# A change to a kernel

A Trainium2 kernel in Tile for eight cores. Each change is traced through the code before it is run; then its result is given, and at the end why.

## The inputs

From the reference program:

~~~python
D_MODEL = 1024
BATCH = 1
SEQ = 512
DEPTH = 2
N_A = DEPTH // 2
N_B = DEPTH - N_A
CONV_WIDTH = 31
N_HEADS = 8
HEAD_DIM = 64
V_DIM = 2 * HEAD_DIM
QK_WIDTH = 2 * N_HEADS * HEAD_DIM
V_WIDTH = N_HEADS * V_DIM
N_BUCKETS = 32
MAX_DISTANCE = 128
Q_BLOCK = 128
N_EXPERTS = 16
N_GROUPS = 4
EXPERTS_PER_GROUP = N_EXPERTS // N_GROUPS
TOP_K = 2
D_EXPERT = 512
ALPHA = (2.0 * DEPTH) ** 0.25
BETA = (8.0 * DEPTH) ** -0.25
LN_EPS = 1e-5
kernel_name = "yoco_conformer_diffattn_grouped_moe"
_drawn_inputs = setup_float32
def setup_float32(seed: int = 0) -> dict:
    key = jax.random.key(0)
    ks = jax.random.split(key, 32)
    nrm = jax.random.normal
    D, f32 = D_MODEL, jnp.float32
    w_kv_k = nrm(ks[9], (D, QK_WIDTH), f32) * D ** -0.5
    w_kv_v = nrm(ks[10], (D, V_WIDTH), f32) * D ** -0.5 * BETA
    return {
        "x": nrm(ks[0], (BATCH, SEQ, D), f32),
        "a_w_pw1": nrm(ks[1], (N_A, D, 2 * D), f32) * D ** -0.5,
        "a_b_pw1": 0.02 * nrm(ks[2], (N_A, 2 * D), f32),
        "a_w_dw": nrm(ks[3], (N_A, CONV_WIDTH, D), f32) * CONV_WIDTH ** -0.5,
        "a_b_dw": 0.02 * nrm(ks[4], (N_A, D), f32),
        "a_ln_g": 1.0 + 0.02 * nrm(ks[5], (N_A, D), f32),
        "a_ln_b": 0.02 * nrm(ks[6], (N_A, D), f32),
        "a_w_pw2": nrm(ks[7], (N_A, D, D), f32) * D ** -0.5 * BETA,
        "a_b_pw2": 0.02 * nrm(ks[8], (N_A, D), f32),
        "w_kv": jnp.concatenate([w_kv_k, w_kv_v], axis=1),
        "b_w_q": nrm(ks[11], (N_B, D, QK_WIDTH), f32) * D ** -0.5,
        "b_lambda": 0.1 * nrm(ks[12], (N_B, 4, HEAD_DIM), f32),
        "b_subln_g": 1.0 + 0.02 * nrm(ks[13], (N_B, V_DIM), f32),
        "b_w_o": nrm(ks[14], (N_B, V_WIDTH, D), f32) * V_WIDTH ** -0.5 * BETA,
        "rel_bias": 0.5 * nrm(ks[15], (N_BUCKETS, N_HEADS), f32),
        "ln_mix_g": 1.0 + 0.02 * nrm(ks[16], (DEPTH, D), f32),
        "ln_mix_b": 0.02 * nrm(ks[17], (DEPTH, D), f32),
        "ln_ffn_g": 1.0 + 0.02 * nrm(ks[18], (DEPTH, D), f32),
        "ln_ffn_b": 0.02 * nrm(ks[19], (DEPTH, D), f32),
        "router_w": nrm(ks[20], (D, N_EXPERTS), f32) * D ** -0.5,
        "router_bias": 0.01 * nrm(ks[21], (N_EXPERTS,), f32),
        "moe_w_gate": nrm(ks[22], (DEPTH, N_EXPERTS, D, D_EXPERT), f32) * D ** -0.5,
        "moe_w_up": nrm(ks[23], (DEPTH, N_EXPERTS, D, D_EXPERT), f32) * D ** -0.5,
        "moe_w_down": nrm(ks[24], (DEPTH, N_EXPERTS, D_EXPERT, D), f32) * D_EXPERT ** -0.5 * BETA,
    }
def setup_float32(seed=0):
    import zlib
    import numpy as np
    out = dict(_drawn_inputs(seed))
    spreads = {}
    factors = {'a_b_pw1': 3.638, 'b_subln_g': 4.482}
    for name, (base, spread) in spreads.items():
        noise = np.random.default_rng([zlib.crc32(name.encode()), seed]).standard_normal(out[name].shape)
        drawn = base * np.exp(spread * noise) if base else spread * noise
        out[name] = __import__('jax').numpy.asarray(drawn.astype(out[name].dtype))
    for name, factor in factors.items():
        out[name] = (out[name] * factor).astype(out[name].dtype)
    return out
def setup_inputs():
    return {k: jnp.asarray(v).astype(jnp.bfloat16) for k, v in setup_float32(0).items()}
~~~

## The kernel

This version passes the check below. Parts that the changes do not touch are left out, as marked.

~~~python
import math
import numpy as np
import ml_dtypes
from concourse import mybir
import concourse.bass as bass
BF = mybir.dt.bfloat16
F32 = mybir.dt.float32
I32 = mybir.dt.int32
ALU = mybir.AluOpType
ACTF = mybir.ActivationFunctionType
AX = mybir.AxisListType
ENG = mybir.EngineType
GROUPS = [list(range(8))]
EPS = 1e-5
ALPHA = 4.0 ** 0.25
LAM_INIT = 0.8 - 0.6 * math.exp(-0.3)
CW = 31
def input_shard_spec():
    c8 = ("core_a", "core_b", "hbm")
    return {
        "a_w_dw": (None, None, c8),
        "a_b_dw": (None, c8),
        "moe_w_gate": (None, c8, None, None),
        "moe_w_up": (None, c8, None, None),
        "moe_w_down": (None, c8, None, None),
    }
def _bucket(n):
    n = np.maximum(n, 0)
    nf = np.maximum(n, 1).astype(np.float32)
    large = 16 + (np.log(nf / np.float32(16)) / np.float32(math.log(8.0)) * np.float32(16)).astype(np.int32)
    large = np.minimum(large, 31)
    return np.where(n < 16, n, large)
def _consts():
    p = np.arange(128)
    ident = np.eye(128, dtype=np.float32)
    flip = ident[:, ::-1].copy()
    iota = np.tile(p[None, :], (128, 1)).astype(np.float32)
    tri = np.zeros((128, 128), np.float32)
    for t in range(128):
        for k in range(64):
            if k < t % 64:
                tri[k, t] = 1.0
            elif k == t % 64:
                tri[k, t] = -512.0
    oh = np.zeros((128, 384), np.float32)
    rel = 255 - np.arange(384)
    b = _bucket(rel)
    for j in range(384):
        if rel[j] >= 0:
            oh[b[j], j] += 1.0
            oh[31, j] -= 1.0
    id2 = (p[:, None] % 64 == np.arange(64)[None, :]).astype(np.float32)
    cb = np.concatenate([ident, id2, flip, iota, tri, oh], axis=1).astype(ml_dtypes.bfloat16)
    mp = (p[:, None] % 64 == p[None, :] % 64).astype(np.float32) / -1024.0
    j = np.arange(4)[None, :]
    e = np.arange(4)[:, None]
    ntie = np.where(j < e, -1e-30, np.where(j > e, 0.0, 1e-30)).astype(np.float32).reshape(1, 16)
    cf = np.concatenate([ident, mp, np.tile(ntie, (128, 1))], axis=1).astype(np.float32)
    return cb, cf
def kernel(tc, ins, outs):
    nc = tc.nc
    PE, DVE, ACT, POOL, SP = nc.tensor, nc.vector, nc.scalar, nc.gpsimd, nc.sync
    cb_np, cf_np = _consts()
    cb_d = nc.inline_tensor(cb_np, name="const_bf")
    cf_d = nc.inline_tensor(cf_np, name="const_f32")
    rv_d = nc.dram_tensor("rvec_scratch", [1, 384], BF)
    with tc.sbuf_pool(name="w", bufs=1) as wp, tc.sbuf_pool(name="a", bufs=1) as ap, \
            tc.sbuf_pool(name="t", bufs=2) as tp, tc.psum_pool(name="ps", bufs=7) as pp, tc.psum_pool(name="pj", bufs=1) as pj, \
            tc.manual_schedule(engines={ENG.PE, ENG.Activation, ENG.DVE, ENG.SP}):
        def bank(dt=F32):
            return pp.tile([128, 512 if dt == F32 else 1024], dt, tag="ps", name="ps")
        def coll(*parts, **kw):
            with tc.collective(replica_groups=GROUPS, shared_outs=[o for o, _ in parts], sems=len(parts)) as cc:
                incs = [cc.remote_dma_broadcast_einops(o, i, remote_sem=recv, **kw) for recv, (o, i) in zip(cc.sems, parts)]
                for recv, inc, (o, _) in zip(cc.sems, incs, parts):
                    cc.wait_inc(recv, inc, acquire=[o])
        def after(dma, ins):
            tc.add_manual_dep(dma.ins, ins.ins.name, mybir.DependencyInfo(mybir.DependencyClass.Sync, mybir.DependencyReason.DATA),
                              reason="bulk load stays behind the exchange")
        def rsqrt(out, v, n, fill=()):
            fill = iter(fill)
            va = tp.tile([128, n], F32, name="rq_a")
            vb = tp.tile([128, n], F32, name="rq_b")
            t = tp.tile([128, n], F32, name="rq_t")
            DVE.tensor_scalar(out.bitcast(I32), v.bitcast(I32), -0.5, float(0x5F1FFFF9), ALU.mult, ALU.add)
            DVE.tensor_scalar(va[:], v, -0.703952253, None, ALU.mult)
# ... lines 87 to 96 left out
        cb = wp.tile([128, 960], BF, name="cb")
        cf = wp.tile([128, 272], F32, name="cf")
# ... lines 99 to 104 left out
        rows = wp.tile([64, 128], BF, name="rows")
        rows2 = wp.tile([48, 128], BF, name="rows2")
        junk = wp.tile([128, 512], BF, name="junk")
        wpa = wp.tile([128, 8, 128], BF, tag="wq", name="wpa")
        wpg = wp.tile([128, 8, 128], BF, tag="wk", name="wpg")
        xT = wp.tile([128, 8, 512], BF, tag="x8", name="xT")
        NR = 32 + 2 + 1
# ... lines 112 to 123 left out
        actw = wp.tile([128, 1], F32, name="actw")
# ... lines 125 to 127 left out
        wp2 = wp.tile([128, 8, 1024], BF, tag="wbig", name="wp2")
        w2v = ins["a_w_pw2"][0, :, :].rearrange("(k p) c -> p k c", p=128)
        for q in range(2):
            SP.dma_start(out=wp2[:, q * 4:(q + 1) * 4, :], in_=w2v[:, q * 4:(q + 1) * 4, :])
        pid = SP.partition_id()
        for i, nm in enumerate(("ln_mix_g", "ln_mix_b")):
            SP.dma_start(out=rows2[i * 16:(i + 1) * 16, :], in_=ins[nm][:, :].rearrange("l (k p) -> (l k) p", k=8))
# ... lines 135 to 137 left out
        xh = wp.tile([128, 512], BF, name="xh")
        for h in range(2):
            SP.dma_start(out=xh[h * 64:(h + 1) * 64, :], in_=ins["x"][0, bass.ds(pid * 64, 64), h * 512:(h + 1) * 512])
        def bvec(src, name, dep=None):
            t = wp.tile([128, 512], BF, name=name)
            for h in range(2):
                d = SP.dma_start(out=t[h * 64:(h + 1) * 64, :], in_=src[h * 512:(h + 1) * 512].unsqueeze(0).broadcast_to((64, 512)))
                if dep is not None:
                    after(d, dep)
            return t
        wrb = wp.tile([128, 8, 16], BF, name="wrb")
# ... lines 149 to 151 left out
        def lnvec(nm, l, dep=None):
            lnw[nm, l] = (bvec(ins[nm + "_g"][l, :], f"{nm}g{l}", dep), bvec(ins[nm + "_b"][l, :], f"{nm}b{l}", dep))
        rbb = wp.tile([64, 16], BF, name="rbb")
        relb = wp.tile([32, 1], BF, name="relb")
        lamt = wp.tile([128, 4, 64], BF, name="lamt")
        sgb = wp.tile([128, 128], BF, name="sgb")
        def early_loads(dep):
            lnvec("ln_mix", 0, dep)
            after(SP.dma_start(out=rbb[:], in_=ins["router_bias"][:].unsqueeze(0).broadcast_to((64, 16))), dep)
        def side_loads():
            SP.dma_start(out=relb[:], in_=ins["rel_bias"][:, bass.ds(pid, 1)])
            SP.dma_start(out=lamt[:].rearrange("p a b -> p (a b)"), in_=ins["b_lambda"][0, :, :].rearrange("a b -> (a b)").unsqueeze(0).broadcast_to((128, 256)))
            SP.dma_start(out=sgb[:], in_=ins["b_subln_g"][0, :].unsqueeze(0).broadcast_to((128, 128)))
        mw = {}
        def moe_load(l, e, which, dep=None, halves=(0, 1)):
            for nm in which:
                key = {"g": "moe_w_gate", "u": "moe_w_up", "d": "moe_w_down"}[nm]
                if (l, e, nm) not in mw:
                    mw[l, e, nm] = wp.tile([128, 4, 1024] if nm == "d" else [128, 8, 512], BF, tag=f"w{nm}{e}", name=f"w{nm}")
                t = mw[l, e, nm]
                for q in halves:
                    n = t.shape[1] // 2
                    d = SP.dma_start(out=t[:, q * n:(q + 1) * n, :],
                                     in_=ins[key][l, e, :, :].rearrange("(k p) c -> p k c", p=128)[:, q * n:(q + 1) * n, :])
                    if dep is not None:
                        after(d, dep)
        onesm = wp.tile([128, 128], BF, name="onesm")
        DVE.memset(onesm[:], 1.0 / 1024.0)
        ones1 = wp.tile([64, 128], BF, name="ones1")
        DVE.memset(ones1[:], 1.0)
        c8t = wp.tile([64, 128], BF, name="c8t")
        DVE.memset(c8t[:], 8.0)
        onesf = wp.tile([128, 64], F32, name="onesf")
        POOL.memset(onesf[:], 1.0)
        jps = pj.tile([128, 512], F32, name="jps")
        def warm(n):
            for _ in range(n):
                PE.matmul(jps[:], junk[:, 0:128], junk[:], start=True, stop=True)
        warm(11)
        cv = wp.tile([128, NR], F32, name="cv")
        hb = wp.tile([128, 33], F32, name="hb")
        dg = ap.tile([128, 2, 16, 64], BF, tag="Pm", name="dg")
# ... lines 194 to 208 left out
        G = [wp.tile([128, 32 + 512], BF, name=f"G{g}") for g in range(2)]
        for g in range(2):
            POOL.memset(G[g][:, 0:32], 0.0)
        def pw1(hf, w):
            p = bank()
            for k in range(8):
                PE.matmul(p[:, 0:256], w[:, k, :], xT[:, k, hf * 256:(hf + 1) * 256], start=k == 0, stop=k == 7)
            return p
# ... lines 217 to 221 left out
        for hf in range(2):
            pg, pa = pgs_[hf], pas_[hf]
            th = tp.tile([128, 256], F32, name="th")
            ACT.activation(th[:], pg[:, 0:256], ACTF.Tanh, bias=hb[:, 32:33], scale=0.5)
            aa = tp.tile([128, 256], F32, name="aa")
            ACT.activation(aa[:], pa[:, 0:256], ACTF.Identity, bias=ba)
            o = 32 + hf * 256
            lo, hi = slice(0, 64), slice(64, 128)
# ... lines 230 to 233 left out
        hc = ap.tile([128, 512], BF, name="hc")
# ... lines 235 to 243 left out
        wrf = wp.tile([128, 8, 16], F32, name="wrf")
# ... lines 245 to 247 left out
        gbc = wp.tile([128, 48], F32, name="gbc")
        DVE.tensor_copy(gbc[:], prw[:, 0:48])
        gw = wp.tile([128, 4, 8, 16], F32, name="gw")
        gws = wp.tile([128, 64], F32, name="gws")
        uc = wp.tile([64, 64], F32, name="uc")
        def router_gain():
            for i in range(4):
                POOL.tensor_tensor(gw[:, i], wrf[:], gbc[:, i * 8:(i + 1) * 8].unsqueeze(2).broadcast_to((128, 8, 16)), ALU.mult)
            DVE.tensor_reduce(gws[:].rearrange("p (i e) -> p i e", i=4), gw[:].rearrange("p i k e -> p i e k"), AX.X, ALU.add)
        def router_rows():
            puc = bank()
            PE.matmul(puc[0:64, 0:64], onesf[:], gws[:], start=True, stop=True)
            DVE.tensor_copy(uc[:], puc[0:64, 0:64])
        hr = ap.tile([128, 8, 64], BF, name="hr")
        with tc.issue_after(gcopy.ins):
            coll((hr[:], hc[:].rearrange("p (s f) -> p s f", s=8)), rearrange="R p S f -> S p R f")
        hsq = ap.tile([128, 8, 64], BF, name="hsq")
        hsq_i = DVE.tensor_tensor(hsq[:], hr[:], hr[:], ALU.mult)
# ... lines 266 to 276 left out
        msq = ap.tile([128, 64], F32, name="msq")
        ACT.activation(msq[:], pst[:, 0:64], ACTF.Square)
        mv = ap.tile([128, 64], F32, name="mvc")
        DVE.tensor_copy(mv[:], pst[:, 0:64])
        z = ap.tile([128, 8, 64], F32, tag="x3", name="z")
# ... lines 282 to 285 left out
        nv = ap.tile([128, 64], F32, name="nvc")
        DVE.scalar_tensor_tensor(nv[:], pst[:, 64:128], EPS, msq[:], ALU.add, ALU.subtract)
        rsd = ap.tile([128, 64], F32, name="rsd")
        rsqrt(rsd[:], nv[:], 64)
        zt = ap.tile([128, 8, 64], F32, tag="x2", name="zt")
        hn = ap.tile([128, 8, 64], BF, name="hn")
# ... lines 292 to 299 left out
        res1 = ap.tile([128, 512], F32, tag="res1", name="res1")
        DVE.scalar_tensor_tensor(res1[:], xh[:], ALPHA, bp2[:], ALU.mult, ALU.add)
        with tc.issue_after(zi.ins):
            router_gain()
        def proj_h(src, w):
            ps = bank()
            for k in range(8):
                for h in range(2):
                    PE.matmul(ps[h * 64:(h + 1) * 64, :], src[:, k, :], w[:, k, h * 512:(h + 1) * 512], start=k == 0, stop=k == 7)
            return [ps[:, 0:256], ps[:, 256:512]]
        def ln_h(pc, psc, resid, rsc, gb, name, router=None, heat=0):
            y = tp.tile([128, 512], F32, name="y")
            st = tp.tile([128, 4], F32, name="st")
            sq = tp.tile([128, 512], BF, name="sq")
            for c in range(2):
                cs = slice(c * 256, (c + 1) * 256)
                if rsc is None:
                    DVE.scalar_tensor_tensor(y[:, cs], pc[c], psc, resid[:, cs], ALU.mult, ALU.add, accum_out=st[:, 2 * c:2 * c + 1])
                else:
                    DVE.scalar_tensor_tensor(y[:, cs], resid[:, cs], rsc, pc[c], ALU.mult, ALU.add, accum_out=st[:, 2 * c:2 * c + 1])
                ACT.activation(sq[:, cs], y[:, cs], ACTF.Square, accum_out=st[:, 2 * c + 1:2 * c + 2])
            if router == 0:
                router_rows()
            if router is not None:
                ptr = bank()
                for j in range(4):
                    PE.transpose(ptr[:, j * 128:(j + 1) * 128], y[:, j * 128:(j + 1) * 128], identf)
                xtf = ap.tile([128, 4, 128], F32, tag="res1", name="xtf")
                ACT.copy(xtf[:].rearrange("p a b -> p (a b)"), ptr[:])
            p2 = bank()
            for c in range(2):
                PE.matmul(p2[:, 0:2], mpair, st[:, 2 * c:2 * c + 2], start=c == 0, stop=c == 1)
            t = tp.tile([128, 512], F32, name="lt")
            nm = tp.tile([128, 1], F32, name="lnm")
            ms = tp.tile([128, 1], F32, name="lms")
            var = tp.tile([128, 1], F32, name="var")
            rs = tp.tile([128, 1], F32, name="rs")
            DVE.tensor_copy(nm[:], p2[:, 0:1])
            DVE.tensor_scalar(ms[:], p2[:, 0:1], p2[:, 0:1], EPS, ALU.mult, ALU.subtract)
            DVE.scalar_tensor_tensor(var[:], p2[:, 1:2], -1.0, ms[:], ALU.mult, ALU.subtract)
            for c in range(2 if router is not None else 1):
                cs = slice(c * 256, (c + 1) * 256)
                ACT.activation(t[:, cs], y[:, cs], ACTF.Identity, bias=nm[:])
                POOL.tensor_tensor(t[:, cs], t[:, cs], gb[0][:, cs], ALU.mult)
            def piece(a):
                return lambda: DVE.scalar_tensor_tensor(t[:, a:a + 86], y[:, a:a + 86], nm[:], gb[0][:, a:a + 86], ALU.add, ALU.mult)
            rsqrt(rs[:], var[:], 1, [piece(a) for a in (256, 341, 426)] if router is None else ())
            if heat:
                warm(heat)
            nl = None
            if router is not None:
                pl = bank()
                for k in range(8):
                    h, j = divmod(k, 4)
                    PE.matmul(pl[0:64, 0:16], xtf[:, j, h * 64:(h + 1) * 64], gw[:, router, k, :], start=k == 0, stop=k == 7)
                warm(19)
                nl = tp.tile([64, 16], F32, name="nl")
                DVE.scalar_tensor_tensor(nl[:], uc[:, router * 16:(router + 1) * 16], nm[0:64, :], pl[0:64, 0:16], ALU.mult, ALU.add)
                DVE.scalar_tensor_tensor(nl[:], nl[:], rs[0:64, :], uc[:, (router + 2) * 16:(router + 3) * 16], ALU.mult, ALU.add)
            xb = ap.tile([128, 512], BF, tag="xb", name="xb")
            for c in range(2):
                DVE.scalar_tensor_tensor(xb[:, c * 256:(c + 1) * 256], t[:, c * 256:(c + 1) * 256], rs[:], gb[1][:, c * 256:(c + 1) * 256], ALU.mult, ALU.add)
            def fp32():
                x = ap.tile([128, 512], F32, tag=name, name=name)
                DVE.scalar_tensor_tensor(x[:], t[:], rs[:], gb[1][:], ALU.mult, ALU.add)
                return x
            return xb, fp32, nl
        def late_loads(dep):
            wqv = ins["b_w_q"][0, :, :].rearrange("(k p) c -> p k c", p=128)
            wkv = ins["w_kv"][:, :].rearrange("(k p) c -> p k c", p=128)
            L["wo"] = wp.tile([128, 8, 1024], BF, tag="wbig", name="wo")
            for n in ("wq", "wk", "wv"):
                L[n] = wp.tile([128, 8, 128], BF, tag=n, name=n)
            L["lnf0"] = lnvec("ln_ffn", 0)
            for s in range(2):
                after(SP.dma_start(out=L["wq"][:, :, s * 64:(s + 1) * 64], in_=wqv[:, :, bass.ds(pid * 64 + s * 512, 64)]), dep)
                after(SP.dma_start(out=L["wk"][:, :, s * 64:(s + 1) * 64], in_=wkv[:, :, bass.ds(pid * 64 + s * 512, 64)]), dep)
            after(SP.dma_start(out=L["wv"][:], in_=wkv[:, :, bass.ds(pid * 128 + 1024, 128)]), dep)
            for q in range(2):
                after(SP.dma_start(out=L["wo"][:, q * 4:(q + 1) * 4, :],
# ... lines 380 to 382 left out
        L = {}
        A = {}
        def attn_prep():
            prv = bank()
            PE.matmul(prv[0:1, 0:384], relb[:], oh, start=True, stop=True)
            rvec = wp.tile([1, 384], BF, name="rvec")
# ... lines 389 to 391 left out
            bt = [wp.tile([128, 128], BF, name=f"bt{i}") for i in range(2)]
# ... lines 393 to 395 left out
            sel2 = wp.tile([2, 2, 128], BF, name="sel2")
            for s in range(2):
                DVE.tensor_copy(sel2[:, s, :], ident[0:2, s:s + 1].broadcast_to((2, 128)))
            lp = wp.tile([128, 2, 64], F32, name="lp")
            l4 = lamt[:].rearrange("p (a b) f -> p a b f", b=2)
            DVE.tensor_tensor(lp[:], l4[:, :, 0, :], l4[:, :, 1, :], ALU.mult)
            ls = wp.tile([128, 2], F32, name="ls")
            DVE.tensor_reduce(ls[:], lp[:], AX.X, ALU.add)
            ACT.activation(ls[:], ls[:], ACTF.Exp)
            lam = wp.tile([128, 1], F32, name="lam")
            DVE.tensor_tensor(lam[:], ls[:, 0:1], ls[:, 1:2], ALU.subtract)
            DVE.tensor_scalar(lam[:], lam[:], LAM_INIT, None, ALU.add)
            sg = wp.tile([128, 128], F32, name="sg")
            DVE.tensor_scalar(sg[:], sgb[:], 1.0 - LAM_INIT, None, ALU.mult)
            A.update(bt=bt, sel2=sel2, lam=lam, sg=sg)
        def moe(xb, fp32, nl, l):
            xg = wp.tile([128, 8, 512], BF, tag="x8", name="xg")
            gsnd = ap.tile([64, 8, 2], F32, name=f"gsnd{l}")
            grcv = ap.tile([64, 8, 2], F32, name=f"grcv{l}")
            with tc.collective(replica_groups=GROUPS, shared_outs=[xg[:, :, 0:256], xg[:, :, 256:512], grcv[:]], sems=3) as cc:
                *xsem, gsem = cc.sems
                xinc = [cc.remote_dma_broadcast_einops(xg[:, :, c * 256:(c + 1) * 256], xb[:, c * 256:(c + 1) * 256], remote_sem=xsem[c], repeat="R p f -> S p R f")
                        for c in range(2)]
                ex = tp.tile([64, 16], F32, name="ex")
                ACT.activation(ex[:], nl[:], ACTF.Exp, scale=-1.0)
                DVE.tensor_scalar(ex[:], ex[:], 1.0, None, ALU.add)
                aff = tp.tile([64, 16], F32, name="aff")
                DVE.reciprocal(aff[:], ex[:])
                sel = tp.tile([64, 16], F32, name="sel")
                DVE.tensor_tensor(sel[:], aff[:], rbb[:], ALU.add)
                s4 = sel[:].rearrange("p (g e) -> p g e", g=4)
                dd = tp.tile([64, 4, 4, 4], F32, name="dd")
                DVE.tensor_tensor(dd[:], s4.unsqueeze(2).broadcast_to((64, 4, 4, 4)), s4.unsqueeze(3).broadcast_to((64, 4, 4, 4)), ALU.subtract)
                nt = ntie[0:64, :].rearrange("p (e j) -> p e j", e=4)
                DVE.tensor_tensor(dd[:], dd[:], nt.unsqueeze(1).broadcast_to((64, 4, 4, 4)), ALU.is_gt)
                rank = tp.tile([64, 16], F32, name="rank")
                DVE.tensor_reduce(rank[:].rearrange("p (g e) -> p g e", g=4), dd[:], AX.X, ALU.add)
                s2 = tp.tile([64, 16], F32, name="s2")
                DVE.scalar_tensor_tensor(s2[:], rank[:], 1.5, sel[:], ALU.is_lt, ALU.mult)
                gsc = tp.tile([64, 4], F32, name="gsc")
                DVE.tensor_reduce(gsc[:], s2[:].rearrange("p (g e) -> p g e", g=4), AX.X, ALU.add)
                gd = tp.tile([64, 4, 4], F32, name="gd")
                DVE.tensor_tensor(gd[:], gsc[:].unsqueeze(1).broadcast_to((64, 4, 4)), gsc[:].unsqueeze(2).broadcast_to((64, 4, 4)), ALU.subtract)
                DVE.tensor_tensor(gd[:], gd[:], nt, ALU.is_gt)
                gr = tp.tile([64, 4], F32, name="gr")
                DVE.tensor_reduce(gr[:], gd[:], AX.X, ALU.add)
                afs = tp.tile([64, 16], F32, name="afs")
                DVE.scalar_tensor_tensor(afs[:], rank[:], 1.5, aff[:], ALU.is_lt, ALU.mult)
                g0 = tp.tile([64, 16], F32, name="g0")
                gs = tp.tile([64, 1], F32, name="gs")
                DVE.scalar_tensor_tensor(g0[:].rearrange("p (g e) -> p g e", g=4), gr[:].unsqueeze(2).broadcast_to((64, 4, 4)), 0.5,
                                         afs[:].rearrange("p (g e) -> p g e", g=4), ALU.is_lt, ALU.mult, accum_out=gs[:])
                DVE.reciprocal(gs[:], gs[:])
                DVE.tensor_scalar(gsnd[:].rearrange("p s e -> p (s e)"), g0[:], gs[:], None, ALU.mult)
                ginc = cc.remote_dma_broadcast_einops(grcv[:], gsnd[:], remote_sem=gsem, rearrange="R p S f -> S p R f")
                cc.wait_inc(gsem, ginc, acquire=[grcv[:]])
                for c in range(2):
                    cc.wait_inc(xsem[c], xinc[c], acquire=[xg[:, :, c * 256:(c + 1) * 256]])
            x = fp32()
            mk = ap.tile([64, 8, 2], BF, tag="mk", name="mk")
            mk_i = DVE.tensor_scalar(mk[:], grcv[:], 0.0, None, ALU.is_gt)
            if l == 0:
                moe_load(0, 1, "g", mk_i, (1,))
                moe_load(0, 1, "ud", mk_i)
                moe_load(0, 0, "d", mk_i)
                late_loads(mk_i)
            else:
                moe_load(1, 1, "d", mk_i)
            ppos = bank()
            PE.matmul(ppos[:, 0:16], c8t[:], ones1[:, 0:16], start=True, stop=False)
            PE.matmul(ppos[:, 0:16], tri[0:64, :], mk[:].rearrange("p r e -> p (r e)"), start=False, stop=False)
            for r in range(7):
                PE.matmul(ppos[:, 2 * (r + 1):16], ones1[:], mk[:, r, :].unsqueeze(1).broadcast_to((64, 7 - r, 2)), start=False, stop=r == 6)
            pos = ap.tile([128, 16], F32, tag="pos", name="pos")
            DVE.tensor_copy(pos[:], ppos[:, 0:16])
            ghl = ap.tile([64, 8, 2, 2], BF, tag="ghl", name="ghl")
            pcn = bank()
            for r in range(8):
                PE.matmul(pcn[:, 0:2], ones1[:], mk[:, r, :], start=r == 0, stop=r == 7)
            cm = ap.tile([128, 1], F32, tag="cm", name="cm")
            ci = ap.tile([1, 1], I32, name=f"ci{l}")
            dsn = [ap.tile([128, 8, 256], BF, tag=f"dsn{c}", name="dsn") for c in range(2)]
            def one_pass(q):
                pq = pos
                if q:
                    pq = tp.tile([128, 16], F32, name="posq")
                    DVE.tensor_scalar(pq[:], pos[:], -128.0 * q, None, ALU.add)
                Pm = ap.tile([128, 8, 2, 128], BF, tag="Pm", name="Pm")
                for r in range(8):
                    for e in range(2):
                        (POOL if (r, e) in ((4, 1), (6, 1), (7, 1)) and not q else DVE).tensor_scalar(Pm[:, r, e, :], iota, pq[:, 2 * r + e:2 * r + e + 1], None, ALU.is_equal)
                if not q:
                    DVE.tensor_copy(ghl[:, :, :, 0], grcv[:])
                    DVE.tensor_tensor(ghl[:, :, :, 1], grcv[:], ghl[:, :, :, 0], ALU.subtract)
                    DVE.tensor_reduce(cm[:], pcn[:, 0:2], AX.X, ALU.max)
                    DVE.tensor_copy(ci[:], cm[0:1, :])
                tail = l == 1 and q == 0
                if tail:
                    Pt = tail_onehot(128)
                gb = [bank() for _ in range(4)]
                W = 192 if tail else 128
                xgt = ap.tile([128, 8 * 384], BF, tag="xgt", name="xgt")[:, 0:16 * W].rearrange("p (k e s) -> p k e s", k=8, e=2)
                for jh in range(2):
                    for r in range(8):
                        for j in (2 * jh, 2 * jh + 1):
                            for h in range(2):
                                PE.matmul(gb[h * 2 + jh][:, (j % 2) * 256:(j % 2) * 256 + 256], xg[h * 64:(h + 1) * 64, r, j * 128:(j + 1) * 128],
                                          Pm[h * 64:(h + 1) * 64, r, :, :].rearrange("p e s -> p (e s)"),
                                          start=(r == 0 and j % 2 == 0), stop=r == 7, skip_group_check=True)
                    for h in range(2):
                        i = h * 2 + jh
                        (DVE.tensor_copy if h else ACT.copy)(xgt[:, i * 2:(i + 1) * 2, :, 0:128], gb[i][:].rearrange("p (k e s) -> p k e s", k=2, e=2))
                if tail:
                    tail_gather(Pt, xgt[:, :, :, 128:192])
                hm = []
                for e in range(2):
                    wg, wu = mw[l, e, "g"], mw[l, e, "u"]
                    D = 512 // W
                    pgu = [[bank() for _ in range(4 // D)] for _ in range(2)]
                    if e and l == 0 and q == 0:
                        attn_prep()
                    h_ = ap.tile([128, 4 * 192], BF, tag=f"hm{e}", name=f"hm{e}")[:, 0:4 * W].rearrange("p (d s) -> p d s", d=4)
                    for w, p in ((wg, pgu[0]), (wu, pgu[1])):
                        for ks in ((0, 1, 4, 5), (2, 3, 6, 7)):
                            for dt in range(4):
                                for k in ks:
                                    PE.matmul(p[dt // D][:, (dt % D) * W:(dt % D + 1) * W], w[:, k, dt * 128:(dt + 1) * 128], xgt[:, k, e, :],
                                              start=k == 0 and dt % D == 0, stop=k == 7, skip_group_check=True)
                    for b in range(4 // D):
                        pg, pu = (pgu[i][b][:, 0:D * W] for i in range(2))
                        t1 = tp.tile([128, 512], F32, name="t1")
                        ACT.activation(t1[:, 0:D * W], pg, ACTF.Tanh, scale=0.5)
                        DVE.scalar_tensor_tensor(t1[:, 0:D * W], t1[:, 0:D * W], 1.0, pg, ALU.add, ALU.mult)
                        DVE.tensor_tensor(h_[:, b * D:(b + 1) * D, :].rearrange("p a b -> p (a b)"), t1[:, 0:D * W], pu, ALU.mult)
                    hm.append(h_)
                pgs = bank()
                for e in range(2):
                    for r in range(8):
                        PE.matmul(pgs[:, e * 2:e * 2 + 2], Pm[0:64, r, e, :], ghl[:, r, e, :], start=r == 0, stop=r == 7)
                ppt = bank(BF)
                for e in range(2):
                    for r in range(8):
                        PE.transpose(ppt[:, e * 512 + r * 64:e * 512 + (r + 1) * 64], Pm[0:64, r, e, :], ident[0:64, 0:64])
                gsl0 = tp.tile([128, 4], F32, name="gsl0")
                DVE.tensor_copy(gsl0[:], pgs[:, 0:4])
                gsl = ap.tile([128, 2], F32, tag="gsl", name="gsl")
                DVE.tensor_tensor(gsl[:], gsl0[:, 0:4:2], gsl0[:, 1:4:2], ALU.add)
                DVE.tensor_scalar(gsl[:], gsl[:], 0.5, None, ALU.mult)
                PT = ap.tile([128, 2, 8, 64], BF, tag="PT", name="PT")
                DVE.tensor_copy(PT[:].rearrange("p e r t -> p (e r t)"), ppt[:])
                if tail:
                    gst, PTt = tail_slots(Pt)
                ys = []
                for e in range(2):
                    wd = mw[l, e, "d"]
                    y_ = ap.tile([128, 1024], BF, tag=f"ym{e}", name=f"ym{e}")
                    py = [bank() for _ in range(2)]
                    for dt in range(4):
                        for h in range(2):
                            PE.matmul(py[h][:], hm[e][:, dt, 0:128], wd[:, dt, h * 512:(h + 1) * 512], start=dt == 0, stop=dt == 3)
                    DVE.tensor_scalar(y_[:, 512:1024], py[1][:], gsl[:, e:e + 1], None, ALU.mult)
                    ACT.activation(y_[:, 0:512], py[0][:], ACTF.Copy, scale=gsl[:, e:e + 1])
                    ys.append(y_)
                if tail:
                    yt = tail_down([hm[e][:, :, 128:192] for e in range(2)], gst)
                parts = [(PT[:, e], ys[e]) for e in range(2)] + ([(PTt[:], yt)] if tail else [])
                def comb(pc, c, s2_, n):
                    P_, y_ = parts[n]
                    for s in range(2):
                        for h in range(2):
                            PE.matmul(pc[h * 64:(h + 1) * 64, s * 256:(s + 1) * 256], P_[:, s2_ * 2 + s, :],
                                      y_[:, h * 512 + c * 256:h * 512 + (c + 1) * 256], start=n == 0 and s == 0, stop=n == len(parts) - 1, skip_group_check=True)
                for c in range(2):
                    pcs = []
                    for s2_ in range(4):
                        pcs.append(bank())
                        if c == 0:
                            comb(pcs[s2_], c, s2_, 0)
                    for s2_ in range(4):
                        for n in range(1 - c, len(parts)):
                            comb(pcs[s2_], c, s2_, n)
                        dst = dsn[c][:, s2_ * 2:s2_ * 2 + 2, :].rearrange("p a b -> p (a b)")
                        if q:
                            DVE.tensor_tensor(dst, pcs[s2_][:], dst, ALU.add)
                        else:
                            (DVE.tensor_copy if s2_ % 2 else ACT.copy)(dst, pcs[s2_][:])
            def tail_onehot(base):
                pq = tp.tile([128, 16], F32, name="posq")
                DVE.tensor_scalar(pq[:], pos[:], -float(base), None, ALU.add)
                Pm = ap.tile([128, 8, 2, 64], BF, tag="Pm2", name="Pm2")
                for r in range(0, 8, 4):
                    DVE.tensor_tensor(Pm[:, r:r + 4].rearrange("p r e s -> p (r e) s"), iota[:, 0:64].unsqueeze(1).broadcast_to((128, 8, 64)),
                                      pq[:, 2 * r:2 * r + 8].unsqueeze(2).broadcast_to((128, 8, 64)), ALU.is_equal)
                return Pm
            def tail_gather(Pm, xgt):
                gb = [bank() for _ in range(2)]
                for r in range(8):
                    for j in range(4):
                        for h in range(2):
                            PE.matmul(gb[h][:, j * 128:(j + 1) * 128], xg[h * 64:(h + 1) * 64, r, j * 128:(j + 1) * 128],
                                      Pm[h * 64:(h + 1) * 64, r, :, :].rearrange("p e s -> p (e s)"),
                                      start=(r == 0 and j == 0), stop=r == 7, skip_group_check=True)
                for h in range(2):
                    (DVE.tensor_copy if h else ACT.copy)(xgt[:, h * 4:(h + 1) * 4], gb[h][:].rearrange("p (k e s) -> p k e s", k=4, e=2))
            def tail_hidden(xgt):
                pg, pu = bank(), bank()
                for w, p in (("g", pg), ("u", pu)):
                    for k in range(8):
                        for e in range(2):
                            PE.matmul(p[e * 64:(e + 1) * 64, :], xgt[:, k, e, :], mw[l, e, w][:, k, :], start=k == 0, stop=k == 7)
                t1 = tp.tile([128, 512], F32, name="t1")
                ACT.activation(t1[:], pg[:], ACTF.Tanh, scale=0.5)
                DVE.scalar_tensor_tensor(t1[:], t1[:], 1.0, pg[:], ALU.add, ALU.mult)
                hm = ap.tile([128, 512], BF, tag="hmt", name="hm2")
                DVE.tensor_tensor(hm[:], t1[:], pu[:], ALU.mult)
                return hm
            def tail_slots(Pm):
# ... lines 613 to 619 left out
                gsl = ap.tile([128, 2], F32, tag="gsl2", name="gsl2")
# ... lines 621 to 623 left out
                PT = ap.tile([128, 8, 64], BF, tag="PT2", name="PT2")
                DVE.tensor_copy(PT[:].rearrange("p r t -> p (r t)"), ppt[:, 0:512])
                return gsl, PT
            def tail_turn(hm):
                pht = bank(BF)
                for dt in range(4):
                    PE.transpose(pht[:, dt * 128:(dt + 1) * 128], hm[:, dt * 128:(dt + 1) * 128], ident)
                hT = ap.tile([128, 4, 128], BF, tag="hT", name="hT")
                ACT.copy(hT[:].rearrange("p a b -> p (a b)"), pht[:, 0:512])
                return [hT[:, :, e * 64:(e + 1) * 64] for e in range(2)]
            def tail_down(hT, gsl):
                y_ = ap.tile([128, 1024], BF, tag="ymt", name="y2")
# ... lines 636 to 646 left out
            def tail_pass(base):
                Pm = tail_onehot(base)
                xgt = ap.tile([128, 8 * 384], BF, tag="xgt", name="xgt2")[:, 0:1024].rearrange("p (k e s) -> p k e s", k=8, e=2)
                tail_gather(Pm, xgt)
                hm = tail_hidden(xgt)
                hT = tail_turn(hm)
                gsl, PT = tail_slots(Pm)
# ... lines 654 to 664 left out
            one_pass(0)
            rv = nc.values_load(ci[0:1, 0:1], engines=[ENG.PE, ENG.Activation, ENG.DVE], min_val=0, max_val=512,
                                skip_runtime_bounds_check_because="a count of 512 tokens")
            def beyond_192():
                with tc.If(rv > 192):
                    tail_pass(192)
                    with tc.If(rv > 256):
                        one_pass(2)
                        one_pass(3)
            if l == 1:
                beyond_192()
            else:
                with tc.If(rv > 128):
                    tail_pass(128)
                    beyond_192()
            rc = [ap.tile([128, 8, 256], BF, tag=f"rc{c}", name="rc") for c in range(2)]
            coll(*[(rc[c][:], dsn[c][:]) for c in range(2)], rearrange="R p S f -> S p R f")
            ps = [bank()[:, 0:256] for _ in range(2)]
            for c in range(2):
# ... lines 684 to 690 left out
        x2t = ap.tile([128, 2, 256], BF, name="x2t")
        for c in range(2):
# ... lines 693 to 695 left out
            xa.append(wp.tile([128, 8, 2, 2, 64], BF, tag=f"xa{c}", name="xa"))
        warm(9)
        coll(*[(xa[c][:].rearrange("p r j h t -> p r (j h t)"), x2t[:, c, :]) for c in range(2)], repeat="R p f -> S p R f")
        x2 = x2f()
        pq, pk, pv = bank(), bank(), jps
        def v_part(c, jj):
            for j, h in ((jj, 0), (jj, 1)):
                k = h * 4 + c * 2 + j
                for tt in range(4):
                    for th_ in range(2):
                        PE.matmul(pv[th_ * 64:(th_ + 1) * 64, tt * 128:(tt + 1) * 128], xa[c][:, 2 * tt + th_, j, h, :], L["wv"][:, k, :],
                                  start=c + j + h + tt == 0, stop=c * j * h == 1, skip_group_check=True)
        def qk_part(w, p, c):
            for j in range(2):
                for h in range(2):
                    m = PE.matmul(p[:], w[:, h * 4 + c * 2 + j, :], xa[c][:, :, j, h, :], start=c + j + h == 0, stop=c * j * h == 1)
            return m
# ... lines 713 to 715 left out
        qk_part(L["wq"], pq, 1)
        v_part(0, 0)
        moe_load(1, 0, "gu", kfirst)
        moe_load(1, 1, "gu", kfirst)
        moe_load(1, 0, "d", kfirst)
        qT = ap.tile([128, 512], BF, name="qT")
        kT = ap.tile([128, 512], BF, name="kT")
        vv = ap.tile([128, 4, 130], BF, name="vv")
        POOL.memset(vv[:, :, 128:130], 1.0)
        DVE.tensor_copy(kT[:], pk[:])
        ACT.mul(qT[:, 256:512], pq[:, 256:512], 0.125)
# ... lines 727 to 730 left out
        nmx = ap.tile([128, 8], F32, name="nmx")
        o_ = ap.tile([128, 4, 128], F32, name="o_")
        ssq = ap.tile([128, 4], F32, name="ssq")
        def banks(*rows):
            bs, off, out = [bank() for _ in range(2)], 0, {}
            for i in rows:
                n = (i + 1) * 128
                out[i] = [b[:, off:off + n] for b in bs]
                off += n
            return bs, out, off
        def scores(*rows):
            _, o, _ = banks(*rows)
            for i in rows:
                for s in range(2):
                    PE.matmul(o[i][s], qT[hd[s], blk[i]], kT[hd[s], 0:(i + 1) * 128], start=i == rows[0], stop=False, skip_group_check=True)
            for i in rows:
                for s in range(2):
                    PE.matmul(o[i][s][:, blk[i]], flip, bt[0][:], start=False, stop=i == 0, skip_group_check=True)
                    if i:
                        PE.matmul(o[i][s][:, blk[i - 1]], flip, bt[1][:], start=False, stop=True, skip_group_check=True)
            for i in rows:
                for s in range(2):
                    DVE.tensor_reduce(nmx[:, 2 * i + s:2 * i + s + 1], o[i][s], AX.X, ALU.max, negate=True)
        def probs(*rows):
            bs, o, n = banks(*rows)
            for i in rows:
                for j in range(i + 1):
                    for s in range(2):
                        PE.matmul(o[i][s][:, blk[j]], kT[hd[s], blk[j]], qT[hd[s], blk[i]], start=j == 0 and i == rows[0], stop=False, skip_group_check=True)
            for i in rows:
                for s in range(2):
                    PE.matmul(o[i][s][:, blk[i]], bt[0][:], flip, start=False, stop=False, skip_group_check=True)
                    if i:
                        PE.matmul(o[i][s][:, blk[i - 1]], bt[1][:], flip, start=False, stop=False, skip_group_check=True)
            return bs, o, n
        def turn_max(i):
            PE.transpose(pnm[0:2, blk[i]], nmx[:, 2 * i:2 * i + 2], identf)
        def copy_max(i):
            nmT = tp.tile([2, 128], BF, name=f"nmT{i}")
            ACT.copy(nmT[:], pnm[0:2, blk[i]])
            return nmT
        def less_max(pr, nmT, s):
            _, o, _ = pr
            for i in o:
                PE.matmul(o[i][s], sel2[:, s, :], nmT[i][:].unsqueeze(1).broadcast_to((2, i + 1, 128)), start=False, stop=True, skip_group_check=True)
        def exps(pr, s):
            bs, o, n = pr
            e_ = tp.tile([128, 512], BF, name=f"e{s}")
            ACT.activation(e_[:, 0:n], bs[s][:, 0:n], ACTF.Exp)
            off = 0
            for i in o:
                et[i, s] = e_[:, off:off + (i + 1) * 128]
                off += (i + 1) * 128
        def attend(i):
            po = bank()
            for s in range(2):
                for j in range(i + 1):
                    PE.matmul(po[:, s * 256:s * 256 + 130], et[i, s][:, blk[j]], vv[:, j, :], start=j == 0, stop=j == i, skip_group_check=True)
            return po
        def combine(pos_):
            rr = {i: tp.tile([128, 2], F32, name=f"rr{i}") for i in pos_}
            t2 = {i: tp.tile([128, 128], F32, name=f"at{i % 2}") for i in pos_}
            for i, po in pos_.items():
                DVE.reciprocal(rr[i][:], po[:, 128:512:256])
            for i in pos_:
                DVE.tensor_tensor(rr[i][:, 1:2], rr[i][:, 1:2], lam[:], ALU.mult)
            for i, po in pos_.items():
                DVE.tensor_scalar(t2[i][:], po[:, 256:384], rr[i][:, 1:2], None, ALU.mult)
            for i, po in pos_.items():
                DVE.scalar_tensor_tensor(o_[:, i, :], po[:, 0:128], rr[i][:, 0:1], t2[i][:], ALU.mult, ALU.subtract)
        def squares(*rows):
            for i in rows:
                sq = tp.tile([128, 128], BF, name="osq")
                if i:
                    ACT.activation(sq[:], o_[:, i, :], ACTF.Square, accum_out=ssq[:, i:i + 1])
                else:
                    DVE.scalar_tensor_tensor(sq[:], o_[:, i, :], 1.0, o_[:, i, :], ALU.mult, ALU.mult, accum_out=ssq[:, i:i + 1])
        pf = bank(BF)
        ofT = ap.tile([128, 512], BF, name="ofT")
        def norm():
            vs = tp.tile([128, 4], F32, name="ovs")
            DVE.tensor_scalar(vs[:], ssq[:], 1.0 / 128.0, EPS, ALU.mult, ALU.add)
            rsv = tp.tile([128, 4], F32, name="orsv")
            rsqrt(rsv[:], vs[:], 4)
            for i in range(4):
                of = tp.tile([128, 128], BF, name=f"of{i % 2}")
                DVE.scalar_tensor_tensor(of[:], o_[:, i, :], rsv[:, i:i + 1], sg[:], ALU.mult, ALU.mult)
                PE.transpose(pf[:, blk[i]], of[:], ident)
                if i % 2:
                    cs = slice((i - 1) * 128, (i + 1) * 128)
                    ACT.copy(ofT[:, cs], pf[:, cs])
        et, nmT = {}, {}
        scores(3)
        scores(2)
        scores(1, 0)
        pnm = bank()
        v_part(0, 1)
        v_part(1, 0)
        turn_max(3)
        nmT[3] = copy_max(3)
        st3 = probs(3)
        less_max(st3, nmT, 0)
        less_max(st3, nmT, 1)
        v_part(1, 1)
        DVE.tensor_copy(vv[:, :, 0:128], pv[:].rearrange("p (a b) -> p a b", a=4))
        exps(st3, 0)
        turn_max(2)
        turn_max(1)
        turn_max(0)
        nmT[2] = copy_max(2)
        st2 = probs(2)
        less_max(st2, nmT, 0)
        less_max(st2, nmT, 1)
        exps(st3, 1)
        nmT[1] = copy_max(1)
        nmT[0] = copy_max(0)
        st1 = probs(1, 0)
        p3 = attend(3)
        exps(st2, 0)
        exps(st2, 1)
        less_max(st1, nmT, 0)
        less_max(st1, nmT, 1)
        combine({3: p3})
        exps(st1, 0)
        p2_ = attend(2)
        exps(st1, 1)
        combine({2: p2_})
        squares(3, 2)
        combine({i: attend(i) for i in (1, 0)})
        squares(1, 0)
        warm(17)
        norm()
        warm(7)
        oT = ap.tile([128, 8, 64], BF, name="oT")
        coll((oT[:], ofT[:].rearrange("p (s f) -> p s f", s=8)), rearrange="R p S f -> S p R f")
        pm1, x3, _ = moe(*ln_h(proj_h(oT, L["wo"]), None, x2, ALPHA, lnw["ln_mix", 1], "x3", router=1), 1)
        x4, _, _ = ln_h(pm1, None, x3, ALPHA, lnw["ln_ffn", 1], "x4")
        xo = [ap.tile([128, 8, 256], BF, tag=f"rc{c}", name="xo") for c in range(2)]
        coll(*[(xo[c][:], x4[:, c * 256:(c + 1) * 256]) for c in range(2)], repeat="R p f -> S p R f")
        for c in range(2):
            for h in range(2):
                (ACT if h else SP).dma_start(out=outs[0][0, :, h * 512 + c * 256:h * 512 + (c + 1) * 256].rearrange("(r t) f -> t r f", r=8),
                             in_=xo[c][h * 64:(h + 1) * 64, :, :])
~~~

## The check

Each version is built for the chip and then run in the instruction-level simulator with its race detector on. The run must end, and the outputs must be finite and agree with the reference within bounds. A version can fail by a data race, a semaphore race, a deadlock, NaN or inf, wrong values, a read of memory that it has not written, or a refusal by the build. The simulator fills memory that was never written with NaN and refuses most reads of bytes that still belong to an earlier tile. Tile gives a tile its slot at its first write; tiles of one tag take their slots in the order in which the code first writes them, while other ready work may be reordered; a deadlock over slots is found when the kernel is built. The race detector takes semaphore waits and drains, with what follows from them, as order. Queue order serves between TensorE's matmuls and transposes, except in the row-tile case below; on another engine it does not order a compute instruction's write after an earlier compute instruction's read, whatever the distance. It also counts as data races, when nothing orders them, two engines on one PSUM bank and 32-partition quadrant, reads included; two matmuls from different row tiles of one tiling mode into one bank and quadrant; and two Pool instructions in which different Q7 cores both read or both write the same 16 partitions, the cores being counted from each operand's start partition. A wait on an engine's compute instruction covers its earlier compute instructions. Most reads of SBUF or PSUM bytes last written under another tensor's name are refused, padding included.

## Change 1, to the kernel above

~~~diff
--- before.py
+++ after.py
@@ -3,6 +3,7 @@
 import ml_dtypes
 from concourse import mybir
 import concourse.bass as bass
+from concourse.replica_groups import PhysicalAddress, get_dma_mask_from_physical, logical_to_physical_core_id
 BF = mybir.dt.bfloat16
 F32 = mybir.dt.float32
 I32 = mybir.dt.int32
@@ -484,18 +485,20 @@
                 for r in range(8):
                     for e in range(2):
                         (POOL if (r, e) in ((4, 1), (6, 1), (7, 1)) and not q else DVE).tensor_scalar(Pm[:, r, e, :], iota, pq[:, 2 * r + e:2 * r + e + 1], None, ALU.is_equal)
+                tail = l == 1 and q == 0
+                if tail:
+                    Pt = tail_onehot(128)
                 if not q:
                     DVE.tensor_copy(ghl[:, :, :, 0], grcv[:])
                     DVE.tensor_tensor(ghl[:, :, :, 1], grcv[:], ghl[:, :, :, 0], ALU.subtract)
                     DVE.tensor_reduce(cm[:], pcn[:, 0:2], AX.X, ALU.max)
                     DVE.tensor_copy(ci[:], cm[0:1, :])
-                tail = l == 1 and q == 0
-                if tail:
-                    Pt = tail_onehot(128)
                 gb = [bank() for _ in range(4)]
                 W = 192 if tail else 128
                 xgt = ap.tile([128, 8 * 384], BF, tag="xgt", name="xgt")[:, 0:16 * W].rearrange("p (k e s) -> p k e s", k=8, e=2)
                 for jh in range(2):
+                    if tail and jh:
+                        tail_gather(Pt, xgt[:, :, :, 128:192])
                     for r in range(8):
                         for j in (2 * jh, 2 * jh + 1):
                             for h in range(2):
@@ -505,8 +508,6 @@
                     for h in range(2):
                         i = h * 2 + jh
                         (DVE.tensor_copy if h else ACT.copy)(xgt[:, i * 2:(i + 1) * 2, :, 0:128], gb[i][:].rearrange("p (k e s) -> p k e s", k=2, e=2))
-                if tail:
-                    tail_gather(Pt, xgt[:, :, :, 128:192])
                 hm = []
                 for e in range(2):
                     wg, wu = mw[l, e, "g"], mw[l, e, "u"]
@@ -825,25 +826,24 @@
         scores(1, 0)
         pnm = bank()
         v_part(0, 1)
-        v_part(1, 0)
         turn_max(3)
         nmT[3] = copy_max(3)
         st3 = probs(3)
         less_max(st3, nmT, 0)
         less_max(st3, nmT, 1)
-        v_part(1, 1)
-        DVE.tensor_copy(vv[:, :, 0:128], pv[:].rearrange("p (a b) -> p a b", a=4))
         exps(st3, 0)
+        exps(st3, 1)
+        v_part(1, 0)
         turn_max(2)
         turn_max(1)
         turn_max(0)
-        nmT[2] = copy_max(2)
+        for i in (2, 1, 0):
+            nmT[i] = copy_max(i)
         st2 = probs(2)
         less_max(st2, nmT, 0)
         less_max(st2, nmT, 1)
-        exps(st3, 1)
-        nmT[1] = copy_max(1)
-        nmT[0] = copy_max(0)
+        v_part(1, 1)
+        DVE.tensor_copy(vv[:, :, 0:128], pv[:].rearrange("p (a b) -> p a b", a=4))
         st1 = probs(1, 0)
         p3 = attend(3)
         exps(st2, 0)
@@ -866,7 +866,17 @@
         pm1, x3, _ = moe(*ln_h(proj_h(oT, L["wo"]), None, x2, ALPHA, lnw["ln_mix", 1], "x3", router=1), 1)
         x4, _, _ = ln_h(pm1, None, x3, ALPHA, lnw["ln_ffn", 1], "x4")
         xo = [ap.tile([128, 8, 256], BF, tag=f"rc{c}", name="xo") for c in range(2)]
-        coll(*[(xo[c][:], x4[:, c * 256:(c + 1) * 256]) for c in range(2)], repeat="R p f -> S p R f")
+        with tc.collective(replica_groups=GROUPS, shared_outs=[xo[0][:], xo[1][:]], sems=2) as cc:
+            for arm in tc.SwitchCoreId([ENG.Pool]):
+                r = arm.logical % 8
+                to = PhysicalAddress.from_phys(logical_to_physical_core_id(arm.logical - r, arm.node_id_4), node_id=arm.node_id_4)
+                mask = get_dma_mask_from_physical(arm.pa.phys, to.phys)
+                for c in range(2):
+                    cc.remote_dma(xo[c][:, r, :], x4[:, c * 256:(c + 1) * 256], remote_sem=cc.sems[c], pid=to.pnc, routing_id=to.rid, dma_engine_mask=mask)
+                if r == 0:
+                    n = sum(bin(get_dma_mask_from_physical(logical_to_physical_core_id(arm.logical + i, arm.node_id_4), to.phys)).count("1") for i in range(8))
+                    for c in range(2):
+                        cc.wait_inc(cc.sems[c], n, acquire=[xo[c][:]])
         for c in range(2):
             for h in range(2):
                 (ACT if h else SP).dma_start(out=outs[0][0, :, h * 512 + c * 256:h * 512 + (c + 1) * 256].rearrange("(r t) f -> t r f", r=8),
~~~

### Trace

1. The hunks, in order.
   - Import: three helper names from `concourse.replica_groups`.
   - `one_pass`: `tail_onehot(128)` (tags `posq`, `Pm2`) moves ahead of the `ghl`/`cm`/`ci` writes on DVE.
   - `one_pass`: `tail_gather(Pt, ...)` moves from after the gather loop to the start of its second trip, `jh` = 1 (two `ps` banks, columns 128:192 of `xgt`).
   - Attention: `v_part(1, 0)`, `v_part(1, 1)`, the `vv` copy, `exps(st3, 1)` and the `copy_max` calls are reordered (`jps`, `pnm`, tags `ps`, `e0`, `e1`).
   - Output: the `coll` broadcast of `x4` into `xo` becomes a `SwitchCoreId` on Pool with `remote_dma` to one target. `wait_inc` sits under `if r == 0`. The output DMAs are unchanged context.

2. `tail_onehot` earlier. It reads `pos` and `iota`. `pos` is written by `DVE.tensor_copy(pos[:], ppos[:, 0:16])` before `one_pass(0)`. `posq` has two buffers; at l = 1, q = 0 the tail makes the first one, since `pq = pos` when q is 0. `ghl` is first read by the `pgs` matmuls and `ci` by `values_load` after the pass, both still later. This closes.

3. `tail_gather` between the halves. Does the bank order fit seven slots? First writes run: `gb[0]`, `gb[2]` (jh = 0), two tail banks, `gb[1]`, `gb[3]` (jh = 1).
   - The two jh = 0 banks are read by the copies under jh = 0, issued before the tail starts. At most six gather banks are live, with `pcn` as the seventh, and `pcn` is read by `DVE.tensor_reduce(cm[:], ...)`, issued before any gather copy. `ppos` is released by the copy into `pos`.
   - No wait runs backwards: the evacuations on ACT and DVE precede, in queue order, those of later banks.

4. Are the tail's operands ready and its writes disjoint?
   - `xg` is fully acquired by the two `wait_inc` calls before `x = fp32()`, so all four j are readable at jh = 1.
   - Tail copies write `xgt[:, :, :, 128:192]`; the main copies write 0:128 of the same last axis.
   - In `tail_gather`, h = 0 contracts partitions 0-63 into `gb[0]` and h = 1 contracts 64-127 into `gb[1]`. The two row tiles have separate banks, which the race detector's rule needs.
   - `start=(r == 0 and j == 0)` clears each bank once, before its other columns are written. The Trainium skill's PSUM page says that later matmuls without that flag overwrite where the bit is clear, so j = 1, 2, 3 begin properly. This closes.

5. Attention, the `pv` accumulation in `jps`. Part order is now (0,0), (0,1), (1,0), (1,1), as before. `start` is true only at c = j = h = tt = 0, once for each `th_` half. No `warm` call, which also writes `jps`, falls between `qk_part` and the `vv` copy. That copy comes after `v_part(1, 1)` and before `attend(3)`, the first reader of `vv[:, j, :]`. It closes on that order.

6. Attention, slots. First writes: scores(3) two, scores(2) two, scores(1,0) two, `pnm` one: seven. `st3` takes the slots of scores(3), which the `nmx` reductions free; `turn_max(3)` needs that `nmx` anyway. `st2` and `st1` take the next pairs. `attend(3)` needs a bank freed by `exps(st3, ...)`, both now earlier. `pf` is first written in `norm`, after all of these.
   - `pq` and `pk` could hold slots into the scores, but `qT` and `kT` must be copied before any score matmul, which frees them.

7. Attention, could PE and ACT wait on each other? ACT runs: copy 3, exps(st3,0), exps(st3,1), copies 2, 1, 0. PE runs: turn_max(3), `st3`, both `less_max`, `v_part(1, 0)`, turn_max(2, 1, 0), `probs(2)`, `less_max(st2)`. The exponentials need only the earlier `less_max(st3)`; the copies need turn_max(2..0), which needs no later ACT result.
   - For `pnm`, copy 3 reads the bank that turn_max(2) then writes; Tile orders accesses of two engines to one bank.
   - `e0` and `e1` have two slots and three tiles. The third, from `exps(st1, ...)`, waits for `attend(3)`, issued before it. This closes.

8. Output, shapes and signals. `xo[c][:, r, :]` is [128, 256], and so is `x4[:, c * 256:(c + 1) * 256]`. Ranks 0 to 7 fill slots r = 0 to 7 of each `xo[c]` on the target. `n` sums the engine bits of the masks that the eight senders use; the mask helpers' bodies are not printed, so the count itself rests on them.

9. Output, which cores receive? `r = arm.logical % 8` and `to` is built from `arm.logical - r`.
   - Core 0: r = 0, target 0. Core 3: r = 3, target 0. Core 7: r = 7, target 0.
   - So core 0 receives eight slices per half, while cores 1 to 7 receive none. Formerly `repeat="R p f -> S p R f"` gave every core all eight.

10. Do cores 1 to 7 still read `xo`? The lines after the switch, `(ACT if h else SP).dma_start(out=outs[0]..., in_=xo[c][h * 64:(h + 1) * 64, :, :])`, stand outside the arms, under no condition on the core. Every core issues four of these loads from `xo`. On core 1 no instruction writes `xo[0]` or `xo[1]`, locally or remotely, and its arm has no `wait_inc`.

11. What do those bytes hold? `xo` carries `tag=f"rc{c}"` in `ap`, with one buffer, so it takes the slot of `rc[c]` from `moe` at l = 1. That tile was filled by `coll(*[(rc[c][:], dsn[c][:]) ...])`. On cores 1 to 7 the bytes were last written under the name `rc`, the earlier tile. Listing `xo` in `shared_outs` moves no data to a core that nobody targets. The check refuses most reads of bytes that still belong to an earlier tile. Could core 0 be the only core checked? The read itself is refused wherever it runs, whichever output is compared.

12. Could something fail earlier? The reorderings in steps 2 to 7 close. On core 0 the slices come with `wait_inc(..., acquire=[xo[c][:]])` before the output. The builder's treatment of the switch and of the imported helpers is unseen, and no printed line shows a refusal. The certain fault, on every schedule, is the output DMA's read of `xo` on cores 1 to 7. Wrong values there would come only after that read. The forecast is a refused read of stale tile data at the kernel's end.

Verdict before the run: it reads memory that it has not written, or goes out of bounds (chance of passing: 13 in 100).

### Result

The version read memory that it had not written, or went out of bounds.

~~~text
concourse.bass_interp.WorkerFailure: Worker process crashed during simulation: 3 (exit code 1), 4 (exit code 1), 6 (exit code 1), 7 (exit code 1), 8 (exit code 1)
Worker 3 raised RuntimeError: Attempt to read data for sbuf tensor xo_4464 (id: 336) accessed memory that's potentially conflicting with
- rc_4402 (line 681, id: 322)
(The other workers' errors are in this exception's `raised`, and on stderr.)
~~~

## Trying a fix

Steps 9 to 11 found this fault. Worker 3's `xo_4464` (id 336) lies on `rc_4402` (line 681, id 322), through tag `rc{c}`. A repair must confine the output reads to the receiver. A test on `pid` does so and keeps the single target.

~~~diff
--- before.py
+++ after.py
@@ -878,6 +878,7 @@
                     for c in range(2):
                         cc.wait_inc(cc.sems[c], n, acquire=[xo[c][:]])
-        for c in range(2):
-            for h in range(2):
-                (ACT if h else SP).dma_start(out=outs[0][0, :, h * 512 + c * 256:h * 512 + (c + 1) * 256].rearrange("(r t) f -> t r f", r=8),
-                             in_=xo[c][h * 64:(h + 1) * 64, :, :])
+        with tc.If(pid < 1):
+            for c in range(2):
+                for h in range(2):
+                    SP.dma_start(out=outs[0][0, :, h * 512 + c * 256:h * 512 + (c + 1) * 256].rearrange("(r t) f -> t r f", r=8),
+                                 in_=xo[c][h * 64:(h + 1) * 64, :, :])
~~~

Only the core with `pid` 0 reads `xo`, after all eight slices of each half; the others skip the four DMAs. `pid` lives on SP, so all four are issued there. The main risk is that the check compares every core's output, since seven now write none. The builder may also refuse a condition on `pid`, and the mask count, hidden so far, may prove wrong. These weigh about as much as the cure. Chance of passing: 57 in 100.

The patched version passed the check.

The run confirms that the guarded loads close the refused read, that the condition on `pid` builds, and that the check does not need an output written by the other seven cores; the patched version was not run on a chip. This cures the fault and keeps the single target. Confining the reads is not the only possible repair, as the try's "must" suggests: the former broadcast would serve too, but it would take back the single target. The complete `outs[0]` on cores 1 to 7 was already given up by change 1; the patch itself gives up the split of the output DMAs over ACT and SP. No hunk was tested alone.

## Why change 1 failed

The deciding rule is the check's: most reads of SBUF bytes last written under another tensor's name are refused, these output DMAs' reads of `xo` among them. Before the change the `coll` broadcast protected these reads: every core received all eight slices, and its reads of `xo` waited for them. `if r == 0` cannot stand in for that, since `wait_inc` only declares a count and the join pads the other arms up to it.

On a chip, by the code, cores 1 to 7 would store leftover `rc` values to `outs[0]`, though core 0's copy would be complete if the count `n` is right (not run).

The trace in hindsight. Steps 9 to 11 decided it, and they hold. Step 2's words that `ghl` is first read by the `pgs` matmuls are inexact: the second of its two DVE writes already reads `ghl[:, :, :, 0]`, which changes nothing in that step's conclusion. Step 6's words that `qT` must be copied before any score matmul are too strong: `ACT.mul(qT[:, 256:512], ...)` fills the half that rows 3 and 2 use, and only rows 1 and 0 need the other half. Even if `pq` were held until then, `scores(3)` and `scores(2)` would take four of the other six slots, so that step's conclusion stands.

Recounted: four output DMAs per core, seven cores without data, seven `ps` banks in steps 3 and 6. All agree with the code.

Step 12's doubt about the switch and the imported helpers is settled: the version was built and simulated. On step 11's question, five of the eight workers crashed, so at least four of them were not core 0, though the refused read is printed only for worker 3. The patched version passes although cores 1 to 7 write no output, so the comparison does not need theirs.

Step 8 left the mask helpers' bodies unseen. The patched version keeps `n` and passes, so the count held in the simulator. The attention and gather moves of steps 2 to 7 stand in it unchanged.

To carry over. When a broadcast to all cores becomes a send to one core, check every later read of the destination that runs on all cores: a count padded at the join of the arms lets the non-receivers through to bytes that nobody wrote for that tile.
